# A change to a kernel

A Trainium2 kernel in raw Bass. Each change is traced through the code before it is run; then its result is given, and at the end why.

## The inputs

From the reference program:

~~~python
D_MODEL = 1024
BATCH = 1
SEQ = 512
DEPTH = 2
DEC_BATCH = 1
DEC_SEQ = 32
PAST_LEN = 512
CHUNK = 64
N_MIXERS = 2
N_GLA = (DEPTH + 1) // 2
N_DIFF = DEPTH // 2
GLA_HEADS = 4
GLA_DK = D_MODEL // 2 // GLA_HEADS
GLA_DV = D_MODEL // GLA_HEADS
GLA_RANK = 16
GLA_TAU = 16.0
GLA_IN = 2 * GLA_HEADS * GLA_DK + 2 * GLA_HEADS * GLA_DV + GLA_RANK
DIFF_HEADS = D_MODEL // 128
DIFF_HD = 64
DIFF_DV = 2 * DIFF_HD
DIFF_IN = DIFF_HEADS * (4 * DIFF_HD + DIFF_DV)
Q_BLOCK = 128
D_FF = 2816
CONV_W = 3
EPS = 1e-6
kernel_name = 'hybrid_gla_diffattn_convffn_stream_step'
~~~

The reference program's inputs, by name, type and shape:

~~~text
x_prompt: float32 [1, 512, 1024]
x_sample: float32 [1, 32, 1024]
state_gla: float32 [1, 1, 4, 128, 256]
cache_diff_k: float32 [1, 1, 512, 8, 2, 64]
cache_diff_v: float32 [1, 1, 512, 8, 128]
state_ffn_conv: float32 [2, 1, 2, 5632]
c_prompt: float32 [1, 1024]
c_sample: float32 [1, 1024]
norm_mix: float32 [2, 1024]
norm_ffn: float32 [2, 1024]
w_ada: float32 [2, 1024, 6144]
b_ada: float32 [2, 6144]
gla_w_in: float32 [1, 1024, 3088]
gla_w_alpha: float32 [1, 16, 512]
gla_b_alpha: float32 [1, 512]
gla_norm: float32 [1, 256]
gla_w_out: float32 [1, 1024, 1024]
diff_w_in: float32 [1, 1024, 3072]
diff_q_norm: float32 [1, 64]
diff_k_norm: float32 [1, 64]
diff_lambda: float32 [1, 4, 64]
diff_norm: float32 [1, 128]
diff_w_out: float32 [1, 1024, 1024]
ffn_w_in: float32 [2, 1024, 5632]
ffn_conv_w: float32 [2, 3, 5632]
ffn_conv_b: float32 [2, 5632]
ffn_w_out: float32 [2, 2816, 1024]
~~~

## The kernel

This version passes the check below. Parts that the changes do not touch are left out, as marked.

~~~python
import math
from contextlib import ExitStack
import concourse.bass as bass
from concourse import mybir
F32 = mybir.dt.float32
F32R = mybir.dt.float32r
BF16 = mybir.dt.bfloat16
U32 = mybir.dt.uint32
ALU = mybir.AluOpType
ACT = mybir.ActivationFunctionType
AX_X = mybir.AxisListType.X
P = 128
# ... lines 13 to 18 left out
TP, TS = 512, 32
T = TP + TS
# ... lines 21 to 34 left out
DH, HD = 8, 64
EV = 2 * HD
NPAIR = DH // 2
SCALE = HD ** -0.5
# ... lines 39 to 55 left out
VEC = {}
# ... lines 57 to 61 left out
NVEC = _n
VEC_NOW = VEC["conv"][0]
CST = {}
_n = 0
for _name, _k in [("ident", P), ("sel", 2), ("cmask", P), ("bones", P), ("selm", 2 * TS), ("fold", TS), ("smask", TS), ("isc0", 1), ("isc1", 1)]:
    CST[_name] = (_n, _k)
    _n += _k
NCST = _n
CST_NOW = CST["cmask"][0]
# ... lines 71 to 115 left out
    bank, prev = [], []
# ... lines 117 to 153 left out
U_BANK, U_PREV, U_EVAC = place_units()
head_bank = lambda p, idx: 6 if (p == 0 and idx in (1, 3)) or (p and idx == 5) else 7
# ... lines 156 to 191 left out
PIECE_COLS = {None: slice(0, T), 0: slice(0, HALF), 1: slice(HALF, T)}
# ... lines 193 to 244 left out
def hybrid_stream_step(nc, A, O):
    ctx = ExitStack()
    with ctx:
# ... lines 248 to 251 left out
        ps = ctx.enter_context(nc.psum_tensor("ps", [P, 8, 512], F32))
# ... lines 253 to 262 left out
        cst = sb("cst", [P, NCST])
        vec = sb("vec", [P, NVEC])
        ones = sb("ones", [P, P])
        eps = sb("eps", [P, 1])
# ... lines 267 to 269 left out
        sq = sb("sq", [P, 2, T])
# ... lines 271 to 298 left out
        alT = sb("alT", [HD + 2 * RANK + 1, HALF], c=g)
        w_alpha = sb("w_alpha", [HD + 2 * RANK + 1, NQ], c=g)
# ... lines 301 to 324 left out
        lam_in = sb("lam_in", [P, 4, HD], c=d)
# ... lines 326 to 334 left out
        sqq = sb("sqq", [P, 2, T], c=d)
# ... lines 336 to 343 left out
        cpart = lambda name: cst[:, CST[name][0]:CST[name][0] + CST[name][1]]
        vpart = lambda name: vec[:, VEC[name][0]:VEC[name][0] + VEC[name][1]]
        ident, cmask, sel, bones, selm, fold, smask = (cpart(x) for x in ("ident", "cmask", "sel", "bones", "selm", "fold", "smask"))
# ... lines 347 to 362 left out
        sq_flat = sq[:, :, :].rearrange("p a t -> p (a t)")
        c_gla = [a_part[:, :, :].rearrange("p a b -> p (a b)"), sq_flat[:, 0:D]]
        prod_gla = oT[:, KT - 2:KT, :].rearrange("p k t -> p (k t)")[:, 0:D]
        def product_at(i):
            b, c, _, _ = RIDER_AT[i]
            return b, slice(c, c + BC)
        x_squares = [sq_pro[:, i, :] for i in range(5)] + [sq[:, 0, :], sq[:, 1, :], acc[:, :]]
        ada_pairs = lambda ap: ap[:, 0, 0:2 * KT].rearrange("p (t k) g -> p t k g", t=2)
        first_half, second_half = slice(0, KT * BC // 2), slice(KT * BC // 2, KT * BC)
        score_bank = lambda gu: 2 + 2 * (gu % 2)
        vec_in, cst_in, conv_in, masks_in = sem("vec_in"), sem("cst_in"), sem("conv_in"), sem("masks_in")
# ... lines 374 to 392 left out
        ada_mm_ok, ada_part_ok, ada_sel_ok, ada_ok = sem("ada_mm_ok"), sem("ada_part_ok"), sem("ada_sel_ok"), sem("ada_ok")
        sq_ok, acc_ok, sums_ok, rstd_ok = sem("sq_ok"), sem("acc_ok"), sem("sums_ok"), sem("rstd_ok")
        xs_ok, h_hi_ok, h_ok = sem("xs_ok"), sem("h_hi_ok"), sem("h_ok")
        dve_step, act_step = sem("dve_step"), sem("act_step")
        aw_hi_ok, aw_ok, alow_ok, al_one, alT_ok, att_zero = (sem(x) for x in ("aw_hi_ok", "aw_ok", "alow_ok", "al_one", "alT_ok", "att_zero"))
        logit_ok, lsp_ok, logit_out, b_ok, exp_ok, qkd_ok = (sem(x) for x in (
            "logit_ok", "lsp_ok", "logit_out", "b_ok", "exp_ok", "qkd_ok"))
        kd_turned, kd_out, att_ok, att_out = (sem(x) for x in ("kd_turned", "kd_out", "att_ok", "att_out"))
        u_ok, s_ok, o_ok, o_out, o_root, on_ok, on_turned, gated = (sem(x) for x in (
            "u_ok", "s_ok", "o_ok", "o_out", "o_root", "on_ok", "on_turned", "gated"))
        up_ok, conv_ok, silu_ok, prod_ok, act_hi_ok, act_ok = (sem(x) for x in (
            "up_ok", "conv_ok", "silu_ok", "prod_ok", "act_hi_ok", "act_ok"))
        lam_ok, lam_exp, lam_done = sem("lam_ok"), sem("lam_exp"), sem("lam_done")
        hsum_ok, hlog_ok, hinv_ok, heads_ok = (sem(x) for x in ("hsum_ok", "hlog_ok", "hinv_ok", "heads_ok"))
        sc_ok, mx_ok, p_ok, a_ok, a_turned, a_out, av_ok, av_out = (sem(x) for x in (
            "sc_ok", "mx_ok", "p_ok", "a_ok", "a_turned", "a_out", "av_ok", "av_out"))
        ort_ok, od_ok, od_turned, od_hi_ok, od_out = (sem(x) for x in ("ort_ok", "od_ok", "od_turned", "od_hi_ok", "od_out"))
        freed = lambda u: (evac_a if on_act(u) else evac_d, U_EVAC[u])
        block = ctx.enter_context(nc.Block())
        @block.sync
        def _(sp):
            def load(n):
                if n >= NB:
                    return
                if LOW_PREV[n] is not None:
                    sp.wait_ge(unit_done, LAST_U[LOW_PREV[n]] + 1)
                m = block_kt(n) * BC
                sp.dma_start(low_cols(w_raw, n, 0, m), A["wst"][n, :, 0:m]).then_inc(w_in[loaded_at(n)[0]], 16)
            def raw_load(m):
                if m not in RAW_AFTER:
                    return
                i = RAW_AFTER[m]
                if i:
                    sp.wait_ge(unit_done, LAST_U[RAW_FREED[i]] + 1)
                sp.dma_start(v_raw[:, :], A["wst"][ROW_BLOCKS[i]]).then_inc(v_raw_in, 16)
            def ada_load(i):
                sp.dma_start(a_pro[:, i, :, :], A["ada_p"][i].rearrange("p (k c) -> p k c", c=BC)).then_inc(pro_in[i], 16)
            def state_in(h):
                if h < GH:
                    if h >= 2:
                        sp.wait_ge(s_ok, 3 * (h - 2) + 3)
                    sp.dma_start(S_in[:, h % 2, :], A["state_gla"][:, h, :]).then_inc(s_in[h % 2], 16)
            def state_out(h):
                sp.wait_ge(s_ok, 3 * h + 3)
                for grp in range(2):
                    sp.dma_start(O[2 + grp][0, 0, h], S_out[:, h % 2, grp, :]).then_inc(s_stored[h % 2], 16)
            sp.dma_start(vec[:, 0:VEC_NOW], A["vec"][:, 0:VEC_NOW]).then_inc(vec_in, 16)
            sp.dma_start(cst[:, 0:CST_NOW], A["cst"][:, 0:CST_NOW]).then_inc(cst_in, 16)
            for i in range(4):
                sp.dma_start(xT[:, 2 * i:2 * i + 2, :], A["xT"][:, 2 * i:2 * i + 2, :]).then_inc(x_in[i], 16)
            ada_load(0)
            sp.dma_start(w_raw[:, 0, first_half], A["wst"][0, :, first_half]).then_inc(first_in, 16)
            sp.dma_start(aw[:, :, :], A["aw"]).then_inc(aw_in, 16)
            ada_load(1)
            for i in range(2, 5):
                ada_load(i)
            sp.dma_start(w_raw[:, 0, second_half], A["wst"][0, :, second_half]).then_inc(w_in[0], 16)
            for i in range(5, NPRO):
                ada_load(i)
            load(1)
            for r in (0, HD):
                sp.dma_start(w_alpha[r:r + 2 * RANK + 1, :], A["w_alpha"]).then_inc(gla_in, 16)
            sp.dma_start(scan0[:, :], A["scan0"]).then_inc(gla_in, 16)
            load(2)
            sp.dma_start(cst[:, CST_NOW:NCST], A["cst"][:, CST_NOW:NCST]).then_inc(masks_in, 16)
            sp.dma_start(vec[:, VEC_NOW:NVEC], A["vec"][:, VEC_NOW:NVEC]).then_inc(conv_in, 16)
            state_in(0)
            state_in(1)
            raw_load(2)
            for n in range(3, NB):
                load(n)
                raw_load(n)
                done = BL[n - 3]
                if done[0] == "r":
                    h = done[1]
                    if h < GH - 1:
                        state_out(h)
                        state_in(h + 2)
                if done == ("gout", 0):
                    state_out(GH - 1)
                if done == ("up", 1, 3, 1) or done == ("up", 0, 3, 1):
                    pass
                if done == ("down", 0, 2, 0) or done == ("down", 1, 2, 0):
                    l = done[1]
                    sp.wait_ge(up_ok, (l + 1) * 2 * FT)
                    sp.dma_start(O[8][l], new_conv[:, :, :]).then_inc(nc_stored, 16)
                if done == ("down", 0, 3, 3):
                    sp.wait_ge(act_ok, FT)
                    sp.wait_ge(nc_stored, 16)
                    sp.dma_start(lam_in[:, :, :], A["lam"].partition_broadcast(P)).then_inc(lam_loaded, 16)
            for m in range(KT):
                sp.wait_ge(evac_d, U_EVAC[FIRST_U[BN[("down", 1, 3, m // 2)]] + 2 * (m % 2) + 1])
                sp.dma_start(O[0][:, m, :], xT[:, m, :]).then_inc(out_done, 16)
            sp.wait_ge(out_done, 16 * KT)
            sp.wait_ge(nc_stored, 16 * DEPTH)
            for i in range(2):
                sp.wait_ge(s_stored[i], 16 * GH)
                sp.wait_ge(k_stored[i], 16 * NPAIR // 2)
                sp.wait_ge(v_stored[i], 24 * NPAIR)
        @block.gpsimd
        def _(pool):
            pool.memset(ones[:, :], 1.0).then_inc(const_ok, 1)
            pool.memset(eps[:, :], EPS).then_inc(const_ok, 1)
            def row_load(n):
                for t in range(2):
                    if n:
                        pool.wait_ge(arow_ok, 4 * (n - 1) + 2 * (t + 1))
                    if n < len(GLA_RIDERS):
                        pool.dma_start(a_raw[:, t, 0:D], A["ada_g"][n, t]).then_inc(a_in[t], 16)
                    else:
                        pool.dma_start(a_raw[:, t, :], A["ada_r"][n - len(GLA_RIDERS), t]).then_inc(a_in[t], 16)
            def sum_tiles(which):
                for m, half in ACC_PIECES[which]:
# ... lines 506 to 511 left out
                    first = sq[:, 0, c] if m == 1 else acc[:, c]
                    pool.tensor_tensor(acc[:, c], first, sq[:, m % 2, c], ALU.add).then_inc(acc_ok, 1)
            def cache_in(p):
                if p >= 2:
                    pool.wait_ge(av_ok, NU * (p - 2) + NU)
                pool.dma_start(kcT[:, p % 2], A["kcT"][:, 2 * p:2 * p + 2, :]).then_inc(kc_in[p % 2], 16)
                pool.dma_start(vc[:, p % 2], A["vc"][p]).then_inc(kc_in[p % 2], 16)
# ... lines 519 to 521 left out
            def values_out(p):
                pool.wait_ge(evac_d, U_EVAC[LAST_U[BN[("dv", p)]]])
                c = slice(p * BC, (p + 1) * BC)
# ... lines 525 to 535 left out
            for grp in range(2):
                pool.dma_start(c_gla[grp], A["c_row"][grp:grp + 1].partition_broadcast(P)).then_inc(crow_in, 16)
# ... lines 538 to 544 left out
            pool.dma_start(c_row[:, :, 0:D], A["c_row"].partition_broadcast(P)).then_inc(crow_in, 16)
# ... lines 546 to 563 left out
            pool.dma_start(c_row[:, :, 0:D], A["c_row"].partition_broadcast(P)).then_inc(crow_in, 16)
# ... lines 565 to 568 left out
        def _(pe):
            mm = pe.matmul
            def three(out, lhs_hi, lhs_lo, rhs_hi, rhs_lo, first, last):
                mm(out, lhs_hi, rhs_hi, start=first, stop=False)
                mm(out, lhs_hi, rhs_lo, start=False, stop=False)
                return mm(out, lhs_lo, rhs_hi, start=False, stop=last)
            def unit_terms(u, k):
# ... lines 576 to 578 left out
                if kind == "doutB":
                    c, s = slice(t % 2 * P, (t % 2 + 1) * P), slice(half * HALF, (half + 1) * HALF)
# ... lines 581 to 585 left out
                c = slice(t * P, (t + 1) * P)
                if kind == "down":
                    s = slice(0, HALF) if half == 0 else slice(HALF, W)
                    x_hi, x_lo = act_hi[:, BL[n][2] % 2, k, s], act_lo[:, BL[n][2] % 2, k, s]
                elif kind == "doutA":
                    s = slice(half * HALF, (half + 1) * HALF)
                    x_hi, x_lo = od_hi[:, k, s], od_lo[:, k, s]
                else:
                    s = slice(half * HALF, (half + 1) * HALF)
# ... lines 595 to 599 left out
            def sample_rows(u):
# ... lines 601 to 604 left out
                for k in range(KT):
                    j = k % 4
                    ins = mm(ps[TS * j:TS * (j + 1), U_BANK[u], 0:BC], x[:, k, :], v_raw[:, k * BC:(k + 1) * BC],
# ... lines 608 to 646 left out
            def ada_mm(i):
                pe.wait_ge(pro_in[i], 16)
                src = lambda k: a_pro[:, i, k, :]
# ... lines 650 to 652 left out
                for k in range(KT):
                    j = k % 4
                    ins = mm(ps[32 * j:32 * j + 32, b, c], c_st[:, k, :], src(k), start=(k < 4), stop=(k >= 4), skip_group_check=True)
                ins.then_inc(ada_mm_ok, 1)
            def ada_sel(i):
                pe.wait_ge(ada_part_ok, i + 1)
                _, _, b, c = RIDER_AT[i]
                for t in range(2):
                    ins = mm(ps[:, b, c + 2 * t:c + 2 * t + 2], a_part[:, i % 4, t * P:(t + 1) * P], sel[:, :], start=True, stop=True)
                ins.then_inc(ada_sel_ok, 1)
            def column_sums(src, first, last):
                for half in range(2):
                    ins = mm(ps[:, 4 + half, 0:HALF], ones[:, :], src[:, half * HALF:(half + 1) * HALF], start=first, stop=last)
                return ins
            def keep_warm(n, bank):
                for _ in range(n):
                    mm(ps[:, bank, 0:P], ident, ident, start=True, stop=True)
            def stats(which, half):
                c = PIECE_COLS[half]
                pe.wait_ge(acc_ok, acc_at(which, KT - 2, half))
                mm(ps[:, 4 + half, 0:HALF], ones[:, :], acc[:, c], start=True, stop=False)
                pe.wait_ge(sq_ok, sq_at(which, KT - 1, half))
                mm(ps[:, 4 + half, 0:HALF], ones[:, :], sq[:, (KT - 1) % 2, c], start=False, stop=True).then_inc(sums_ok, 1)
# ... lines 676 to 699 left out
            def first_tile(k, turned=None, piece=None):
                us = block_units(("qk", 0))
                cols = [slice(half * HALF, (half + 1) * HALF) for half in range(2)]
# ... lines 703 to 709 left out
                for u in us:
                    out, wh, wl, xh, xl = unit_terms(u, k)
                    mm(out, wh, xh, start=(k == 0), stop=False)
# ... lines 713 to 716 left out
                for half in range(2):
                    mm(ps[0:2 * RANK, 4 + half, 0:HALF], aw_hl[:, k, :], h_hi[:, k, cols[half]], start=(k == 0), stop=False)
# ... lines 719 to 722 left out
                for u in us:
                    out, wh, wl, xh, xl = unit_terms(u, k)
                    mm(out, wl, xh, start=False, stop=False)
                if piece is not None:
                    ada_mm(piece)
                pe.wait_ge(h_ok, k + 1)
                for u in us:
                    out, wh, wl, xh, xl = unit_terms(u, k)
                    ins = mm(out, wh, xl, start=False, stop=(k == KT - 1))
                    if k == KT - 1:
                        ins.then_inc(unit_done, 1)
                for half in range(2):
                    ins = mm(ps[0:2 * RANK, 4 + half, 0:HALF], aw_hl[:, k, :], h_lo[:, k, cols[half]], start=False, stop=(k == KT - 1))
# ... lines 736 to 739 left out
            for n in WARM_COLS:
                for k in range(6):
                    mm(ps[:, 3, 0:n], h_lo[:, 0, k * 16:k * 16 + P], h_lo[:, 0, 0:n], start=True, stop=True)
            pe.wait_ge(cst_in, 16)
# ... lines 744 to 755 left out
            def gate_logits(h):
# ... lines 757 to 763 left out
                for half in range(2):
                    r = slice(half * HD, half * HD + 2 * RANK + 1)
                    ins = mm(ps[:, 2 + half, 0:HALF], w_alpha[r, h * DK:(h + 1) * DK], alT[r, :], start=True, stop=True)
                ins.then_inc(logit_ok, 1)
            def keys_and_scores(h):
# ... lines 769 to 774 left out
                for j in range(4):
                    ins = mm(ps[TS * j:TS * (j + 1), 6, 0:P], kd[:, s, TP:T], ident, start=True, stop=True)
                ins.then_inc(kd_turned, 1)
                for r in range(NPR):
                    for c in range(2):
                        t = slice(r * P + c * CHUNK, r * P + (c + 1) * CHUNK)
                        mm(ps[c * CHUNK:(c + 1) * CHUNK, 3, t], ke[:, s, t], qe[:, s, t], start=True, stop=True)
                for j in range(4):
                    ins = mm(ps[TS * j:TS * (j + 1), 6, P:P + TS], ke[:, s, TP:T], qe[:, s, TP:T], start=True, stop=True)
                ins.then_inc(att_ok, 1)
            def state_terms(h, pair):
# ... lines 786 to 793 left out
                for r in (2 * pair, 2 * pair + 1):
                    for c in range(2):
                        e = slice(c * CHUNK, (c + 1) * CHUNK)
                        ins = mm(ps[:, 4 + c, (r % 2) * DV:(r % 2 + 1) * DV], kd_r[e, r * P:(r + 1) * P], v_r[e, s, r, :], start=True, stop=True)
                ins.then_inc(u_ok, 1)
            def outputs(h, r, b):
                s = h % 2
                if r < NPR:
                    for c in range(2):
                        e = slice(c * CHUNK, (c + 1) * CHUNK)
                        t = slice(r * P + c * CHUNK, r * P + (c + 1) * CHUNK)
                        mm(ps[e, b, 0:DV], att[e, t], v_r[e, s, r, :], start=True, stop=False, skip_group_check=True)
                    for c in range(2):
                        n = 2 * r + c
                        if n:
                            ins = mm(ps[c * CHUNK:(c + 1) * CHUNK, b, 0:DV], qe[:, s, n * CHUNK:(n + 1) * CHUNK], SB[:, n - 1, :],
                                     start=False, stop=True, skip_group_check=True)
                else:
                    mm(ps[0:TS, b, 0:DV], att_s[:, :], v_r[:, s, NPR, :], start=True, stop=False, skip_group_check=True)
                    ins = mm(ps[0:TS, b, 0:DV], qe[:, s, TP:T], S_in[:, s, :], start=False, stop=True, skip_group_check=True)
# ... lines 814 to 821 left out
            def gla_slot(h):
# ... lines 823 to 853 left out
                mm(ps[:, 3 if last else 4, 0:DV], kd_s[:, :], v_r[:, s, NPR, :], start=True, stop=True).then_inc(u_ok, 1)
# ... lines 855 to 861 left out
            gate_logits(0)
            units(v0[1:])
            for h in range(GH):
                gla_slot(h)
            pe.wait_ge(s_ok, 3 * GH)
            first_block(("gout", 0), 1, range(0, 4))
            turn_outputs(GH - 1, (4, 5, 6))
            first_block(("gout", 0), 1, range(4, 8))
            units(block_units(("gout", 1)))
            us = pair_units(("gout", 2))
            units(us[0:5])
            stats(1, 0)
            units(us[5:8])
            def ffn(l):
                for kind, c in FFN_ORDER:
                    if kind == "down":
                        pe.wait_ge(act_ok, l * FT + C0[c] + CH[c])
                    for b in range(CH[c] if kind == "up" else D // BC):
                        name = (kind, l, c, b)
                        if name in PAIR_OF and kind == "up":
                            first_pair(1 + 2 * l, name)
                        elif name == QUAD[0]:
                            units(QUAD_UNITS[0:10])
                            stats(2, 0)
                            units(QUAD_UNITS[10:16])
                        elif name not in PAIRED and name not in QUAD:
                            units(block_units(name))
            ffn(0)
            def head_sums(p, idx):
                if p >= NPAIR:
                    return
                n, which, piece = 6 * p + idx, idx // 3, idx % 3
                src = (sq, sqq)[which]
                us = block_units((("dk", "dq")[which], p))
                pe.wait_ge(*freed(us[1 if piece == 0 else 3]))
                if p == 0 and idx < 5:
                    if idx >= 2:
                        pe.wait_ge(hlog_ok, idx - 1)
                else:
                    pe.wait_ge(hlog_ok, n)
                if idx == 0:
                    if p >= 2:
                        pe.wait_ge(od_out, 3 * (p - 1))
                    if p:
                        pe.wait_ge(av_out, NU * (p - 1))
                if p and idx == 5:
                    pe.wait_ge(a_out, NU * (p - 1) + NU - 2)
                rhs = src[:, piece, 0:TP] if piece < 2 else src[:, :, TP:T]
                mm(ps[:, head_bank(p, idx), 0:TP if piece < 2 else 2 * TS], bones, rhs, start=True, stop=True).then_inc(hsum_ok, 1)
            def turn_heads(p, part, bank):
                if part == 0:
                    pe.wait_ge(od_ok, p + 1)
                    pe.wait_ge(hlog_ok, min(6 * p + 12, 6 * NPAIR))
                elif bank == 7:
                    pe.wait_ge(od_out, 3 * p + part)
                if part < 2:
                    for r in range(NPR):
                        ins = pe.transpose(ps[:, bank, r * P:(r + 1) * P], od_rows[:, p % 2, r, part * EV:(part + 1) * EV], ident)
                else:
                    ins = pe.transpose(ps[:, bank, 0:2 * TS], od_s[:, p % 2, :], ident[0:2 * TS, 0:2 * TS])
                ins.then_inc(od_turned, 1)
            def scores(gu):
                p, i = divmod(gu, NU)
                if p >= NPAIR:
                    return
                j, r = UNIT_ORDER[i]
                s = p % 2
                b = score_bank(gu)
                if gu >= 2:
                    pe.wait_ge(p_ok, gu - 1)
                pe.wait_ge(heads_ok, 6 * p + 3 + (3 if j is None else j + 1))
                if j is None:
                    pe.wait_ge(kc_in[s], 32 * (p // 2 + 1))
                    for jj in range(2):
                        for c in range(2):
                            e = slice(c * HD, (c + 1) * HD)
                            q = 32 * (2 * jj + c)
                            mm(ps[q:q + TS, b, :], qT[e, s, jj, TP:T], kcT[e, s, jj, :], start=True, stop=True)
                    for jj in range(2):
                        for c in range(2):
                            e = slice(c * HD, (c + 1) * HD)
                            q = 32 * (2 * jj + c)
                            ins = mm(ps[q:q + TS, b + 1, 0:TS], qT[e, s, jj, TP:T], kT[e, s, jj, TP:T], start=True, stop=True)
                else:
                    nk = (r + 1) * P
                    for c in range(2):
                        e = slice(c * HD, (c + 1) * HD)
                        ins = mm(ps[:, b + c, 0:nk], qT[e, s, j, r * P:(r + 1) * P], kT[e, s, j, 0:nk], start=True, stop=True)
                ins.then_inc(sc_ok, 1)
            def turn_weights(gu):
                p, i = divmod(gu, NU)
                j, r = UNIT_ORDER[i]
                s = gu % 2
                pe.wait_ge(a_ok, gu + 1)
                free = gu if gu and value_bank(gu - 1) == 6 else gu - 1
                if free > 0:
                    pe.wait_ge(av_out, free)
                if i == NU - 2 and p < NPAIR - 1:
                    pe.wait_ge(hlog_ok, 6 * p + 12)
                if j is None:
                    keys = pr[:, s].rearrange("p c n -> p (c n)")
                    for b in range(NPAST):
                        mm(ps[:, 6, b * 2 * TS:(b + 1) * 2 * TS], keys[:, b * P:(b + 1) * P], selw[:, p % 2, :], start=True, stop=True)
                    for q in range(4):
                        ins = mm(ps[TS * q:TS * (q + 1), 6, NPAST * 2 * TS:(NPAST + 1) * 2 * TS], keys[:, PAST:PAST + TS], selw[:, p % 2, :],
# ... lines 967 to 971 left out
            def values(gu):
# ... lines 973 to 977 left out
                if b6 == 7:
                    pe.wait_ge(av_out, gu)
                    pe.wait_ge(hlog_ok, min(6 * p + (11 if i == NU - 3 else 12), 6 * NPAIR))
# ... lines 981 to 984 left out
                if j is None:
                    for b in range(NPAST + 1):
                        for jj in range(2):
                            e = slice(jj * EV, (jj + 1) * EV)
                            v = vc[:, s, b, e] if b < NPAST else vd[:, s, NPR, e]
                            ins = mm(ps[jj * TS:(jj + 1) * TS, 6, 0:EV], aT[:, gu % 2, b * 2 * TS + jj * TS:b * 2 * TS + (jj + 1) * TS], v,
                                     start=(b == 0), stop=(b == NPAST), skip_group_check=True)
                    for jj in range(2):
                        ins = mm(ps[jj * TS:(jj + 1) * TS, 6, EV:2 * EV], fold, vd[:, s, NPR, jj * EV:(jj + 1) * EV], start=True, stop=True,
                                 skip_group_check=True)
                else:
                    for b in range(r + 1):
                        ins = mm(ps[:, b6, 0:EV], aT[:, gu % 2, b * P:(b + 1) * P], vd[:, s, b, j * EV:(j + 1) * EV], start=(b == 0), stop=(b == r))
# ... lines 998 to 1009 left out
            for p in range(NPAIR):
                last = p == NPAIR - 1
                todo = diff_fill(p)
                for i in range(NU):
# ... lines 1014 to 1017 left out
                    for idx in NORM_FIRST.get(i, []):
                        head_sums(p + 1, idx)
# ... lines 1020 to 1023 left out
                    for idx in NORM_THEN.get(i, []):
                        head_sums(p + 1, idx)
# ... lines 1026 to 1038 left out
        def _(act):
# ... lines 1040 to 1053 left out
            def square(which, m, half=None):
# ... lines 1055 to 1063 left out
                A_(sq[:, m % 2, c] if which else x_squares[m], xT[:, m, c], ACT.Square).then_inc(sq_ok, 1)
# ... lines 1065 to 1070 left out
            def root(which):
                act.wait_ge(sums_ok, which + 1)
                hv = acc[:, :].rearrange("p (a t) -> p a t", a=2)
                step.then(A_(hv, ps[:, 4:6, 0:HALF], ACT.Ln, bias=eps[:, :], scale=1.0 / D))
                A_(acc[:, :], acc[:, :], ACT.Exp, scale=-0.5).then_inc(rstd_ok, 1)
            def half_root(which, half):
                act.wait_ge(sums_ok, sums_at(which, half))
                c = PIECE_COLS[half]
                step.then(A_(acc[:, c], ps[:, 4 + half, 0:HALF], ACT.Ln, bias=eps[:, :], scale=1.0 / D))
                A_(acc[:, c], acc[:, c], ACT.Exp, scale=-0.5).then_inc(rstd_ok, 1)
            def half_modulated(which, half, ks):
                l, sub = which // 2, which % 2
                for k in ks:
                    act.wait_ge(xs_ok, XS_BASE[which] + KT * half + k + 1)
                    for grp, c in ((0, slice(0, HALF)),) if half == 0 else ((0, slice(HALF, TP)), (1, slice(TP, T))):
                        ins = A_(h_hi[:, k, c], sq[:, k % 2, c], ACT.Identity, bias=ada[:, l, 3 * sub * KT + k, grp:grp + 1])
                    ins.then_inc(h_hi_ok, 1)
            def part(i):
                act.wait_ge(ada_mm_ok, i + 1)
                if i >= 4:
                    act.wait_ge(ada_sel_ok, i - 3)
                b, c = product_at(i)
                act.copy(a_part[:, i % 4, :], ps[:, b, c]).then_inc(ada_part_ok, 1)
            def modulated(which, k):
                l, sub = which // 2, which % 2
                act.wait_ge(xs_ok, KT * which + k + 1)
                for grp, c in ((0, slice(0, TP)), (1, slice(TP, T))):
                    ins = A_(h_hi[:, k, c], sq[:, k % 2, c], ACT.Identity, bias=ada[:, l, 3 * sub * KT + k, grp:grp + 1])
                ins.then_inc(h_hi_ok, 1)
            def output_hi(src, k):
                act.copy(h_hi[:, k, :], src[:, k, :]).then_inc(h_hi_ok, 1)
            def evacuate(u, then_split=True):
                n, t, half = UNITS[u]
                kind = BL[n][0]
                if kind not in ACT_KINDS:
                    if u == LAST_U[n] and then_split:
                        split(n + 2)
                    return
                act.wait_ge(unit_done, u + 1)
                b = U_BANK[u]
                s = slice((half or 0) * HALF, ((half or 0) + 1) * HALF)
                if kind == "qk":
                    A_(qk[:, BL[n][1] % 2, t, s], ps[:, b, 0:HALF], ACT.Identity, scale=DK ** -0.5 if t == 0 else 1.0).then_inc(evac_a, 1)
                elif kind == "r":
                    if t == 0 and half == 0 and BL[n][1] >= 2:
                        act.wait_ge(gated, BL[n][1] - 1)
                    A_(rT[:, BL[n][1] % 2, t, s], ps[:, b, 0:HALF], ACT.Silu).then_inc(evac_a, 1)
                elif kind in ("dk", "dq"):
                    p = BL[n][1]
                    squares, dst, gain_ = (sq, kT, k_gain) if kind == "dk" else (sqq, qT, st[:, 0:1])
                    if t == 0 and half == 0 and p:
                        act.wait_ge(heads_ok, 6 * p - (3 if kind == "dk" else 0))
                        if p >= 2:
                            act.wait_ge(sc_ok, NU * (p - 1))
                            if kind == "dk":
                                act.wait_ge(k_stored[p % 2], 16 * (p // 2))
                    A_(squares[:, t, s], ps[:, b, 0:HALF], ACT.Square)
                    A_(dst[:, p % 2, t, s], ps[:, b, 0:HALF], ACT.Identity, scale=gain_).then_inc(evac_a, 1)
                if u == LAST_U[n] and then_split:
                    split(n + 2)
            def evacuate_all(us):
                for u in us:
                    evacuate(u)
            act.wait_ge(vec_in, 16)
            act.wait_ge(c_zero, 1)
            A_(c_st[:, :, 0:2], c_vec, ACT.Silu).then_inc(c_ok, 1)
            act.wait_ge(const_ok, 2)
            ready_root()
            for k in range(KT):
                square(0, k)
            root(0)
            part(0)
            act.wait_ge(first_in, 16)
            act.copy(w_hi[:, 0, first_half], w_raw[:, 0, first_half]).then_inc(first_hi_ok, 1)
            act.wait_ge(aw_in, 16)
            act.copy(aw_hl[:, :, 0:RANK], aw[:, :, :]).then_inc(aw_hi_ok, 1)
            modulated(0, 0)
            part(1)
            modulated(0, 1)
            part(2)
            modulated(0, 2)
            part(3)
            modulated(0, 3)
            part(4)
            act.wait_ge(w_in[0], 16)
            act.copy(w_hi[:, 0, second_half], w_raw[:, 0, second_half]).then_inc(w_hi_ok, 1)
            modulated(0, 4)
            part(5)
            modulated(0, 5)
            part(6)
            modulated(0, 6)
            part(7)
            act.wait_ge(w_in[1], 16)
            act.copy(w_hi[:, 1, first_half], w_raw[:, 1, first_half]).then_inc(next_hi_ok, 1)
            modulated(0, 7)
            act.copy(w_hi[:, 1, second_half], w_raw[:, 1, second_half]).then_inc(w_hi_ok, 1)
            def gates(h):
                if h >= GH:
                    return
                act.wait_ge(logit_ok, h + 1)
                hv = lambda ap: ap.rearrange("p (a t) -> p a t", a=2)
                step.then(A_(hv(t1[:, :]), ps[:, 2:4, 0:HALF], ACT.Abs))
                step.then(A_(t1[:, :], t1[:, :], ACT.Exp, scale=-1.0))
                A_(t1[:, :], t1[:, :], ACT.Ln, bias=1.0).then_inc(lsp_ok, 1)
            def decays(h):
                if h >= GH:
                    return
                s = h % 2
                act.wait_ge(b_ok, h + 1)
                if h >= 2:
                    act.wait_ge(o_ok, NR * (h - 1))
                A_(dec[:, s, 0:NCH], bb[:, 0:TP].rearrange("p (c t) -> p c t", t=CHUNK)[:, :, CHUNK - 1], ACT.Exp, scale=1.0 / TAU)
                A_(dec[:, s, NCH:NCH + 1], bb[:, T - 1:T], ACT.Exp, scale=1.0 / TAU)
                A_(qe[:, s, :], bb[:, :], ACT.Exp, scale=1.0 / TAU)
                A_(ke[:, s, :], bb[:, :], ACT.Exp, scale=-1.0 / TAU)
                A_(kd[:, s, :], t1[:, :], ACT.Exp, scale=-1.0 / TAU).then_inc(exp_ok, 1)
# ... lines 1187 to 1195 left out
            def gla_slot(h):
# ... lines 1197 to 1234 left out
                A_(o_ss[:, 0:NPR], o_ss[:, 0:NPR], ACT.Ln, bias=eps[:, :], scale=1.0 / DV)
                step.then(A_(o_ss[0:TS, NPR:NR], o_ss[0:TS, NPR:NR], ACT.Ln, bias=eps[0:TS, :], scale=1.0 / DV))
                A_(o_rt[:, 0:NPR], o_ss[:, 0:NPR], ACT.Exp, scale=-0.5)
                A_(o_rt[0:TS, NPR:NR], o_ss[0:TS, NPR:NR], ACT.Exp, scale=-0.5).then_inc(o_root, 1)
# ... lines 1239 to 1241 left out
            act.copy(alT[HD:HD + 2 * RANK, :], ps[0:2 * RANK, 5, 0:HALF]).then_inc(alT_ok, 1)
# ... lines 1243 to 1321 left out
            def ffn(l):
# ... lines 1323 to 1328 left out
                for kind, c in FFN_ORDER:
                    if kind == "down":
                        if l == 0 and c == 3:
                            squares_of_quad()
                            continue
                        for b in range(D // BC):
                            split(BN[(kind, l, c, b)] + 2)
                        continue
                    if c >= 2:
                        act.wait_ge(unit_done, LAST_U[BN[("down", l, c - 2, 3)]] + 1)
                    for b in range(CH[c]):
                        n = BN[(kind, l, c, b)]
                        j = b % 2
                        for t in range(2):
                            ft = j * FT + C0[c] + 2 * (b // 2) + t
                            u0, u1 = BU[n][2 * t:2 * t + 2]
                            x = up[:, t, :]
                            if BL[n] not in PAIR_OF:
                                head_in(u0, t, l, tile)
                            elif t == 0:
                                head_in(u0, 0, l, tile)
                                head_in(BU[n][2], 1, l, tile)
                            act.wait_ge(unit_done, u1 + 1)
                            b1 = ps[:, U_BANK[u1], :]
                            act.copy(x[:, 2 + HALF:2 + TP], b1[:, 0:PB])
                            act.copy(x[:, TP + 4:T + 4], b1[:, PB:HALF])
                            act.copy(x[:, TP + 2:TP + 4], conv_c[:, 6 * l + 4:6 * l + 6, ft])
                            ends = b1[:, PB - 2:PB - 2 + 2 * TS].rearrange("p (g t) -> p g t", g=2)[:, :, 0:2]
                            act.copy(new_conv[:, ft, :].rearrange("p (g t) -> p g t", g=2), ends).then_inc(evac_a, 1)
                            act.wait_ge(evac_a, U_EVAC[u1])
                            A_(cv1[:, t, :], x[:, 0:W], ACT.Identity, scale=conv_c[:, 6 * l, ft:ft + 1],
                               bias=conv_c[:, 6 * l + 3, ft:ft + 1]).then_inc(up_ok, 1)
                            tile += 1
                            if t == (0 if BL[n] in PAIR_OF else 1):
                                split(n + 2)
                            if j:
                                act.wait_ge(conv_ok, 2 * l + 2 + tile)
                                A_(cv[:, 1, t, :], cv[:, 1, t, :], ACT.Silu).then_inc(silu_ok, 1)
                                gates_done += 1
                                act.wait_ge(prod_ok, gates_done)
                                act.copy(act_hi[:, c % 2, 2 * (b // 2) + t, :], cv[:, 0, t, :]).then_inc(act_hi_ok, 1)
                        ub += 1
            ffn(0)
            def head_norms(p, idx):
                if p >= NPAIR:
                    return
                n, which, piece = 6 * p + idx, idx // 3, idx % 3
                act.wait_ge(hsum_ok, n + 1)
                if piece < 2:
                    x, y = (sq, sqq)[which][:, piece, 0:TP], ps[:, head_bank(p, idx), 0:TP]
                else:
                    x, y = (sq, sqq)[which][:, :, TP:T], ps[:, head_bank(p, idx), 0:2 * TS].rearrange("p (j t) -> p j t", j=2)
                A_(x, y, ACT.Ln, bias=eps[:, :], scale=1.0 / HD).then_inc(hlog_ok, 1)
                act.wait_ge(hlog_ok, n + 1)
                A_(x, x, ACT.Exp, scale=-0.5).then_inc(hinv_ok, 1)
            def exps(gu):
                p, i = divmod(gu, NU)
                if p >= NPAIR:
                    return
                j, r = UNIT_ORDER[i]
                s, b = gu % 2, score_bank(gu)
                act.wait_ge(mx_ok, gu + 1)
                if gu >= 2:
                    act.wait_ge(a_turned, gu - 1)
                if j is None:
                    x = pr[:, s].rearrange("p c n -> p (c n)")
                    A_(x[:, 0:PAST], ps[:, b, :], ACT.Exp, bias=nmx[:, s, 2:3], accum_out=den[:, s, 0:1])
                    A_(x[:, PAST:PAST + TS], ps[:, b + 1, 0:TS], ACT.Exp, bias=nmx[:, s, 2:3],
                       accum_out=den[:, s, 1:2]).then_inc(p_ok, 1)
                else:
                    nk = (r + 1) * P
                    for c in range(2):
                        ins = A_(pr[:, s, c, 0:nk], ps[:, b + c, 0:nk], ACT.Exp, bias=nmx[:, s, c:c + 1], accum_out=den[:, s, c:c + 1])
                    ins.then_inc(p_ok, 1)
            def values_out(gu):
                p, i = divmod(gu, NU)
                j, r = UNIT_ORDER[i]
                act.wait_ge(av_ok, gu + 1)
                if p >= 2 and i == 0:
                    act.wait_ge(od_turned, 3 * p - 3)
                if gu:
                    act.wait_ge(av_out, gu)
                o = p % 2
                if j is None:
                    if p >= 2:
                        act.wait_ge(v_stored[p % 2], 48 * (p // 2))
                    act.copy(od_s[:, o, :], ps[0:2 * TS, 6, 0:EV])
                    act.copy(vfs[:, o, :], ps[0:2 * TS, 6, EV:2 * EV])
                    A_(osq[0:2 * TS, :], ps[0:2 * TS, 6, 0:EV], ACT.Square, accum_out=oss[0:2 * TS, o, 8:9]).then_inc(av_out, 1)
                else:
                    w = inv[:, gu % 4, 0:1]
                    A_(od_rows[:, o, r, j * EV:(j + 1) * EV], ps[:, value_bank(gu), 0:EV], ACT.Identity, scale=w)
                    A_(osq[:, :], ps[:, value_bank(gu), 0:EV], ACT.Square, scale=w, accum_out=oss[:, o, 4 * j + r:4 * j + r + 1]).then_inc(av_out, 1)
            def output_roots(p):
                o = p % 2
                act.wait_ge(av_out, NU * p + NU)
                A_(oss[:, o, 0:8], oss[:, o, 0:8], ACT.Ln, bias=eps[:, :], scale=1.0 / EV)
                step.then(A_(oss[0:2 * TS, o, 8:9], oss[0:2 * TS, o, 8:9], ACT.Ln, bias=eps[0:2 * TS, :], scale=1.0 / EV))
                A_(ort[:, o, 0:8], oss[:, o, 0:8], ACT.Exp, scale=-0.5)
                A_(ort[0:2 * TS, o, 8:9], oss[0:2 * TS, o, 8:9], ACT.Exp, scale=-0.5).then_inc(ort_ok, 1)
            def heads_turned(p, part_, bank):
                act.wait_ge(od_turned, 3 * p + part_ + 1)
                hi, k = (od_hi, 2 * p) if p < NPAIR - 1 else (h_hi, KA)
                if part_ < 2:
                    A_(hi[:, k + part_, 0:TP], ps[:, bank, :], ACT.Identity, scale=st[:, 1:2]).then_inc(od_hi_ok, 1)
                else:
                    A_(hi[:, k:k + 2, TP:T], ps[:, bank, 0:2 * TS].rearrange("p (j t) -> p j t", j=2), ACT.Identity,
                       scale=st[:, 1:2]).then_inc(od_hi_ok, 1)
# ... lines 1437 to 1452 left out
            for p in range(NPAIR):
                last = p == NPAIR - 1
                todo = diff_fill(p)
                for i in range(NU):
# ... lines 1457 to 1459 left out
                    for idx in NORM_FIRST.get(i, []):
                        head_norms(p + 1, idx)
# ... lines 1462 to 1471 left out
                    for idx in NORM_THEN.get(i, []):
                        head_norms(p + 1, idx)
# ... lines 1474 to 1505 left out
        def _(dve):
# ... lines 1507 to 1519 left out
            def ada_add(i):
                dve.wait_ge(ada_sel_ok, i + 1)
                _, _, bank, c = RIDER_AT[i]
                bias = b_ada[:, 0, 0:2 * KT].rearrange("p (t k) -> p t k", t=2)[:, :, i, None].broadcast_to([P, 2, 2])
                TT(ada_pairs(ada)[:, :, i, :], ps[:, bank, c:c + 4].rearrange("p (t g) -> p t g", g=2), bias, ALU.add).then_inc(ada_ok, 1)
# ... lines 1525 to 1547 left out
            def gla_biases():
                dve.wait_ge(arow_ok, GLA_ROWS_DONE)
                t = slice(2 * GLA_RIDERS[0], 2 * GLA_RIDERS[-1] + 2)
# ... lines 1551 to 1563 left out
            def scaled(which, k, rms):
                if k >= 2:
                    dve.wait_ge(h_ok, NORM_H[which] + k - 1)
                for grp, c in ((0, slice(0, TP)), (1, slice(TP, T))):
                    ins = STT(out=sq[:, k % 2, c], in0=xT[:, k, c], scalar=gain[:, k, grp:grp + 1], in1=rms[grp], op0=ALU.mult, op1=ALU.mult)
                ins.then_inc(xs_ok, 1)
            def modulated_lo(which, k):
                l, sub = which // 2, which % 2
                dve.wait_ge(h_hi_ok, NORM_H[which] + k + 1)
                for grp, c in ((0, slice(0, TP)), (1, slice(TP, T))):
                    ins = STT(out=h_lo[:, k, c], in0=sq[:, k % 2, c], scalar=ada[:, l, 3 * sub * KT + k, grp:grp + 1], in1=f32(h_hi[:, k, c]),
                              op0=ALU.add, op1=ALU.subtract)
                ins.then_inc(h_ok, 1)
            def half_scaled(which, half, k):
                if k >= 2:
                    dve.wait_ge(h_ok, NORM_H[which] + KT * half + k - 1)
                for grp, c in ((0, slice(0, HALF)),) if half == 0 else ((0, slice(HALF, TP)), (1, slice(TP, T))):
                    ins = STT(out=sq[:, k % 2, c], in0=xT[:, k, c], scalar=gain[:, k, grp:grp + 1], in1=acc[:, c], op0=ALU.mult, op1=ALU.mult)
                ins.then_inc(xs_ok, 1)
            def half_tiles(which, half, ks):
                l, sub = which // 2, which % 2
                for k in ks:
# ... lines 1586 to 1591 left out
                    for grp, c in ((0, slice(0, HALF)),) if half == 0 else ((0, slice(HALF, TP)), (1, slice(TP, T))):
                        ins = STT(out=h_lo[:, k, c], in0=sq[:, k % 2, c], scalar=ada[:, l, 3 * sub * KT + k, grp:grp + 1], in1=f32(h_hi[:, k, c]),
# ... lines 1594 to 1645 left out
            def output_lo(src, stage, k):
                dve.wait_ge(h_hi_ok, H_BASE[stage] + k + 1)
                TT(h_lo[:, k, :], src[:, k, :], f32(h_hi[:, k, :]), ALU.subtract).then_inc(h_ok, 1)
# ... lines 1649 to 1669 left out
            def stream_unit(u, m, half, gate_row, junk_cols, u_before):
# ... lines 1671 to 1674 left out
                src = ps[:, U_BANK[u], :]
                pieces = [(0, 0, HALF, 0)] if half == 0 else [(0, HALF, TP, 0), (1, TP, T, PB + junk_cols)]
                for grp, c0, c1, at in pieces:
                    ins = STT(out=xT[:, m, c0:c1], in0=src[:, at:at + c1 - c0], scalar=ada[:, l, (gate_row % 6) * KT + m, grp:grp + 1],
# ... lines 1679 to 1697 left out
            dve.wait_ge(vec_in, 16)
# ... lines 1699 to 1920 left out
            def heads_normalised(p, idx):
                if p >= NPAIR:
                    return
                n, which, piece = 6 * p + idx, idx // 3, idx % 3
                dve.wait_ge(hinv_ok, n + 1)
                x, y = (kT, qT)[which][:, p % 2], (sq, sqq)[which]
                if piece < 2:
                    TT(x[:, piece, 0:TP], x[:, piece, 0:TP], y[:, piece, 0:TP], ALU.mult).then_inc(heads_ok, 1)
# ... lines 1929 to 2008 left out
            for p in range(NPAIR):
                last = p == NPAIR - 1
                todo = diff_fill(p)
                for i in range(NU):
# ... lines 2013 to 2018 left out
                    for idx in NORM_FIRST.get(i, []):
                        heads_normalised(p + 1, idx)
# ... lines 2021 to 2037 left out
                    for idx in NORM_THEN.get(i, []):
                        heads_normalised(p + 1, idx)
# ... lines 2040 to 2064 left out
def _layout(inputs):
# ... lines 2066 to 2068 left out
    A = {}
    x = np.concatenate([f("x_prompt")[0], f("x_sample")[0]], axis=0)
    A["xT"] = np.ascontiguousarray(x.reshape(T, KT, P).transpose(2, 1, 0))
    tiles = lambda w: w.reshape(-1, P, w.shape[1]).transpose(1, 0, 2).reshape(P, -1)
# ... lines 2073 to 2101 left out
    A["wst"] = wst
    A["aw"] = np.ascontiguousarray(gw[:, 2 * NQ + 2 * NV:].reshape(KT, P, RANK).transpose(1, 0, 2))
    A["w_alpha"] = np.concatenate([f("gla_w_alpha")[0], f("gla_w_alpha")[0], f("gla_b_alpha")], axis=0)
    A["ada_p"] = np.ascontiguousarray(f("w_ada")[0, :, 0:2 * D].reshape(KT, P, 2, KT, P).transpose(3, 1, 0, 2, 4).reshape(NPRO, P, KT * BC))
    A["c_row"] = np.concatenate([f("c_prompt"), f("c_sample")], axis=0)
    rows = np.zeros((len(FFN_RIDERS + LAST_RIDERS), 2, P, DC), np.float32)
    for n, i in enumerate(FFN_RIDERS + LAST_RIDERS):
        l, b = ADA_ORDER[i]
        for t in range(2):
            e = slice(b * BC + t * P, b * BC + (t + 1) * P)
            rows[n, t, :, 0:D] = f("w_ada")[l][:, e].T
            rows[n, t, :, D] = f("b_ada")[l, e]
    A["ada_r"] = rows
    A["ada_g"] = np.stack([f("w_ada")[0][:, i * BC:(i + 1) * BC].T.reshape(2, P, D) for i in GLA_RIDERS])
    vec = np.zeros((P, NVEC), np.float32)
    def put(name, a):
        c0, k = VEC[name]
        vec[:, c0:c0 + k] = a
# ... lines 2120 to 2131 left out
    A["vec"] = vec
    cst = np.zeros((P, NCST), np.float32)
    part = lambda name: cst[:, CST[name][0]:CST[name][0] + CST[name][1]]
    row = np.arange(P)
    part("ident")[:] = np.eye(P)
    part("cmask")[:] = (row[:, None] <= row[None, :]) & (row[:, None] // CHUNK == row[None, :] // CHUNK)
    for q in range(2):
        part("sel")[q::32, q] = 1.0
        part("bones")[q * HD:(q + 1) * HD, q * HD:(q + 1) * HD] = 1.0
# ... lines 2141 to 2144 left out
    A["cst"] = cst
# ... lines 2146 to 2148 left out
    A["scan0"] = scan0
    A["state_gla"] = np.ascontiguousarray(f("state_gla")[0, 0].transpose(1, 0, 2))
    A["kcT"] = np.ascontiguousarray(f("cache_diff_k")[0, 0].reshape(PAST, DH, EV).transpose(2, 1, 0))
    A["vc"] = np.ascontiguousarray(f("cache_diff_v")[0, 0].reshape(NPAST, P, NPAIR, BC).transpose(2, 1, 0, 3))
    A["lam"] = np.ascontiguousarray(f("diff_lambda")[0])
    return A
def kernel(**inputs):
# ... lines 2156 to 2172 left out
    k = out[4].transpose(2, 1, 0).reshape(T, DH, 2, HD)
# ... lines 2174 to 2177 left out
~~~

## The check

Each version is built for the chip and then run in the instruction-level simulator with its race detector on. The run must end, and the outputs must be finite and agree with the reference within bounds. A version can fail by a data race, a semaphore race, a deadlock, NaN or inf, wrong values, a read of memory that it has not written, or a refusal by the build. The simulator fills memory that was never written with NaN and refuses most reads of bytes that still belong to an earlier tile.

## Change 1, to the kernel above

~~~diff
--- before.py
+++ after.py
@@ -906,8 +906,16 @@
                         pe.wait_ge(av_out, NU * (p - 1))
                 if p and idx == 5:
                     pe.wait_ge(a_out, NU * (p - 1) + NU - 2)
-                rhs = src[:, piece, 0:TP] if piece < 2 else src[:, :, TP:T]
-                mm(ps[:, head_bank(p, idx), 0:TP if piece < 2 else 2 * TS], bones, rhs, start=True, stop=True).then_inc(hsum_ok, 1)
+                b = head_bank(p, idx)
+                if piece < 2:
+                    for q in range(2):
+                        c = slice(q * TP // 2, (q + 1) * TP // 2)
+                        for a in range(2):
+                            e, o = slice(a * HD, (a + 1) * HD), slice((a ^ q) * HD, ((a ^ q) + 1) * HD)
+                            ins = mm(ps[o, b, c], bones[e, e], src[e, piece, c], start=True, stop=True)
+                else:
+                    ins = mm(ps[:, b, 0:2 * TS], bones, src[:, :, TP:T], start=True, stop=True)
+                ins.then_inc(hsum_ok, 1)
             def turn_heads(p, part, bank):
                 if part == 0:
                     pe.wait_ge(od_ok, p + 1)
@@ -1375,10 +1383,13 @@
                 n, which, piece = 6 * p + idx, idx // 3, idx % 3
                 act.wait_ge(hsum_ok, n + 1)
                 if piece < 2:
-                    x, y = (sq, sqq)[which][:, piece, 0:TP], ps[:, head_bank(p, idx), 0:TP]
+                    x, y, c = (sq, sqq)[which][:, piece, 0:TP], ps[:, head_bank(p, idx), 0:TP], slice(TP // 2, TP)
+                    A_(x[:, 0:TP // 2], y[:, 0:TP // 2], ACT.Ln, bias=eps[:, :], scale=1.0 / HD)
+                    A_(x[0:HD, c], y[HD:P, c], ACT.Ln, bias=eps[0:HD, :], scale=1.0 / HD)
+                    A_(x[HD:P, c], y[0:HD, c], ACT.Ln, bias=eps[HD:P, :], scale=1.0 / HD).then_inc(hlog_ok, 1)
                 else:
                     x, y = (sq, sqq)[which][:, :, TP:T], ps[:, head_bank(p, idx), 0:2 * TS].rearrange("p (j t) -> p j t", j=2)
-                A_(x, y, ACT.Ln, bias=eps[:, :], scale=1.0 / HD).then_inc(hlog_ok, 1)
+                    A_(x, y, ACT.Ln, bias=eps[:, :], scale=1.0 / HD).then_inc(hlog_ok, 1)
                 act.wait_ge(hlog_ok, n + 1)
                 A_(x, x, ACT.Exp, scale=-0.5).then_inc(hinv_ok, 1)
             def exps(gu):
~~~

### Trace

1. The diff, hunk by hunk.
- Hunk 1, `head_sums` on TensorE: for `piece < 2` one 128×128 matmul with `bones` over 512 columns becomes four 64×64 matmuls over 256 columns each, into PSUM bank `b = head_bank(p, idx)` (6 or 7). Piece 2 is unchanged. `hsum_ok` is incremented by the last matmul. Touches `sq`, `sqq`, `bones`.
- Hunk 2, `head_norms` on ScalarE: for `piece < 2` one `Ln` becomes three, two of them reading and writing different partition halves. `hlog_ok` is incremented by the last. Touches `sq`/`sqq`, `eps`, the same bank.

2. The four matmuls by hand, with `TP // 2 = 256` and `HD = 64`.
- q=0, a=0: c = 0:256, e = 0:64, o = 0:64. Row tile 0, output partitions 0-63.
- q=0, a=1: c = 0:256, e = 64:128, o = 64:128. Row tile 64, output partitions 64-127.
- q=1, a=0: c = 256:512, e = 0:64, o = 64:128 (`0 ^ 1 = 1`). Row tile 0, output partitions 64-127.
- q=1, a=1: c = 256:512, e = 64:128, o = 0:64 (`1 ^ 1 = 0`). Row tile 64, output partitions 0-63.
The pattern is the same on every trip; only the bank moves. For p=0: idx 0 gives bank 7, idx 1 bank 6, idx 3 bank 6, idx 4 bank 7. For p=1 and p=3: idx 0, 1, 3 and 4 all give bank 7, since only `p and idx == 5` selects 6.

3. Are the values right, if ordering is set aside? `part("bones")[q * HD:(q + 1) * HD, q * HD:(q + 1) * HD] = 1.0` makes `bones[e, e]` a 64×64 block of ones for both a. Each matmul sums the 64 partitions `e` of `src[e, piece, c]` onto all 64 partitions of `o`. Columns 0:256 match the old product. In columns 256:512 the sums of rows 0-63 sit in partitions 64-127 and those of rows 64-127 in partitions 0-63. Hunk 2 undoes the swap: `A_(x[0:HD, c], y[HD:P, c], ...)` and `A_(x[HD:P, c], y[0:HD, c], ...)`. The three writes cover x fully: 128×256 plus twice 64×256. The arithmetic is preserved.

4. Do the written-bits spoil anything? All four matmuls carry `start=True, stop=True`. The third clears the bits of bank b on quadrants 2-3, where the second wrote columns 0:256. Clearing touches bits and not data, and no matmul here accumulates, so the second result stays readable. The four outputs cover all of `ps[:, b, 0:512]`, so ScalarE reads no unwritten word.

5. Are the operands legal? `bones[e, e]` and `src[e, piece, c]` both start at partition 0 or both at 64, and the output starts at 0 or 64, which fits the tile positions. The width of 256 fp32 stays inside one bank. On ScalarE the input half and output half differ in start partition. The kernel already holds `act.copy(alT[HD:HD + 2 * RANK, :], ps[0:2 * RANK, 5, 0:HALF])`, which shows a shift from partition 0 to 64 building. The shift from 64 to 0 has no printed precedent, and the Trainium skill does not say. The bias slices `eps[0:HD, :]` and `eps[HD:P, :]` follow the output partitions, while the input starts on the other half; whether a bias must match the input's start is also not stated there. `eps` is written on all 128 partitions by `pool.memset(eps[:, :], EPS)` and covered by `act.wait_ge(const_ok, 2)`. This leaves a small chance of a build refusal.

6. Do the semaphore counts hold? Each call of `head_sums` still adds 1 to `hsum_ok`, and each call of `head_norms` adds 1 to `hlog_ok`. For p=0, idx=0, ScalarE waits `hsum_ok >= 1`; for p=1, idx=4, n = 10 and the wait is 11; for p=3, idx=5, n = 23 and the wait is 24 = `6 * NPAIR`. The Trainium skill page "TensorE: Matmul & The Clock Gate" states that matmuls complete in program order, so the increment on the fourth matmul covers the first three. The waits that compare against `hlog_ok` are unaffected.

7. Does `Exp` on x wait for all three `Ln`? `act.wait_ge(hlog_ok, n + 1)` follows the third, and the ScalarE queue is strict FIFO. The three write disjoint pieces of x and read only PSUM and `eps`, so none depends on another. The in-place overwrite of `sq` comes after `act.wait_ge(hsum_ok, n + 1)`, by which point all four matmuls have read their slices. The reuse of the bank by the next `head_sums` sits behind `pe.wait_ge(hlog_ok, n)`, or `idx - 1` with alternating banks for p=0. These close.

8. Do the four matmuls conflict with each other in the bank? The table of step 2 by quadrant:
- Quadrants 0-1 of bank b: matmul 1 (row tile 0, columns 0:256) and matmul 4 (row tile 64, columns 256:512).
- Quadrants 2-3 of bank b: matmul 2 (row tile 64, columns 0:256) and matmul 3 (row tile 0, columns 256:512).
Matmuls 2 and 3 are issued back to back, with no `wait_ge` and no `then_inc` between them; the only increment is `ins.then_inc(hsum_ok, 1)` after the loop. They use different row tiles and different column ranges of one bank on the same partitions 64-127. The Trainium skill page "PSUM — Partial Sum Buffer" states that different row tiles cannot write one bank at the same time, that software must synchronise them, and that two TensorE writes from different row tiles of one tiling mode into one bank and quadrant raise the collision error. Disjoint columns do not help, since the unit of collision is bank by quadrant. Program order of start and end does not keep them apart either: matmuls on different row tiles run concurrently, a few nanoseconds apart.

9. Does the passing code show this pattern to be tolerated? `state_terms` sends row tile c to bank `4 + c`, `gate_logits` sends `r` to bank `2 + half`, and the prompt branch of `scores` sends `e` to bank `b + c`. The sample branch of `scores` puts both row tiles into bank b but on separate quadrants `q = 32 * (2 * jj + c)`. In `outputs`, `ps[e, b, 0:DV]` pairs each row tile with its own partitions. Among these 64-row tiled writes none puts two row tiles into one bank and quadrant back to back. The `a ^ q` swap introduces exactly that, first at p=0, idx=0 in bank 7.

10. Weighing. Values, counts, coverage and cross-engine waits close in steps 3, 4, 6 and 7. A build refusal of the partition-shifted `Ln` would come first in time but rests on no stated rule. The conflict of step 8 is present in the instruction stream on every call with `piece < 2`, on every schedule: matmuls 2 and 3, and likewise 1 and 4, write one bank and quadrant from row tiles 0 and 64 with nothing ordering them. The forecast is a PSUM bank conflict reported as a data race at the first `head_sums` call, with a pass possible only if the detector accepts queue order across row tiles.

Verdict before the run: it fails with a data race (chance of passing: 27 in 100).

### Result

The version failed with a data race.

~~~text
PsumBankConflict: PSUM bank conflict (core 0): PE WRITE(ps) and the earlier PE WRITE(ps) both use PSUM bank 7, partitions 64-95, and nothing orders them: the earlier instruction is PE instruction #5290 and engine PE is only synchronized with PE instructions through #5261. PSUM collision: two Tensor Engine matmuls from different row tiles (stationary operands at SBUF partitions 64 and 0, tiling mode 64x64) write the same PSUM bank quadrant (partitions 64-127 and 64-127) without ordering. The PE array runs different row tiles of one tiling mode concurrently; on trn2 this is NRT error 1004 (PSUM_COLLISION) at 4 or more fp32 columns per matmul and silently wrong sums at 1-2 columns.
Prior Instruction I-6412 :  PE Matmult out=[dt.float32@ps_set+265728:[[4096, 64], [1, 256]]] in=[dt.float32@sq_set+69632:[[1088, 64], [1, 256]], dt.float32@cst_set+33346:[[516, 64], [1, 64]]] start_tensor_calc=True stop_tensor_calc=True tile_size=(64, 64) tile_position=(64, 64) 
Current Instruction I-6413 :  PE Matmult out=[dt.float32@ps_set+265984:[[4096, 64], [1, 256]]] in=[dt.float32@sq_set+256:[[1088, 64], [1, 256]], dt.float32@cst_set+258:[[516, 64], [1, 64]]] start_tensor_calc=True stop_tensor_calc=True tile_size=(64, 64) tile_position=(0, 64) 
~~~

## Trying a fix

Step 8 found this fault. I-6412 is its matmul 2 (`tile_position=(64, 64)`) and I-6413 its matmul 3 (`(0, 64)`), both in bank 7, partitions 64-127. The slice `o` built from `a ^ q` pairs them. A repair must give each row tile its own output partitions; the `Ln` reads must follow.

~~~diff
--- before.py
+++ after.py
@@ -912,6 +912,6 @@
                         c = slice(q * TP // 2, (q + 1) * TP // 2)
                         for a in range(2):
-                            e, o = slice(a * HD, (a + 1) * HD), slice((a ^ q) * HD, ((a ^ q) + 1) * HD)
-                            ins = mm(ps[o, b, c], bones[e, e], src[e, piece, c], start=True, stop=True)
+                            e = slice(a * HD, (a + 1) * HD)
+                            ins = mm(ps[e, b, c], bones[e, e], src[e, piece, c], start=True, stop=True)
                 else:
                     ins = mm(ps[:, b, 0:2 * TS], bones, src[:, :, TP:T], start=True, stop=True)
@@ -1386,6 +1386,6 @@
                     x, y, c = (sq, sqq)[which][:, piece, 0:TP], ps[:, head_bank(p, idx), 0:TP], slice(TP // 2, TP)
                     A_(x[:, 0:TP // 2], y[:, 0:TP // 2], ACT.Ln, bias=eps[:, :], scale=1.0 / HD)
-                    A_(x[0:HD, c], y[HD:P, c], ACT.Ln, bias=eps[0:HD, :], scale=1.0 / HD)
-                    A_(x[HD:P, c], y[0:HD, c], ACT.Ln, bias=eps[HD:P, :], scale=1.0 / HD).then_inc(hlog_ok, 1)
+                    A_(x[0:HD, c], y[0:HD, c], ACT.Ln, bias=eps[0:HD, :], scale=1.0 / HD)
+                    A_(x[HD:P, c], y[HD:P, c], ACT.Ln, bias=eps[HD:P, :], scale=1.0 / HD).then_inc(hlog_ok, 1)
                 else:
                     x, y = (sq, sqq)[which][:, :, TP:T], ps[:, head_bank(p, idx), 0:2 * TS].rearrange("p (j t) -> p j t", j=2)
~~~

Row tile 0 now writes only partitions 0-63 and row tile 64 only 64-127, so no quadrant of the bank receives both. The four 64x64 matmuls remain, and every sum lands on its own rows. No semaphore count or space total moves, and the partition-shifted `Ln` disappears. The remaining risk is a conflict with another tiled matmul in bank 6 or 7 later on, hidden by the early stop. A pass is likely. Chance of passing: 88 in 100.

The patched version passed the check.

The run confirms that the collision is gone and that the values agree; the patched version was not run on a chip. The patch cures the fault without added order: each row tile keeps its own partitions. Separate partitions were not the only possible repair, as the text before the patch has it: a wait between the conflicting matmuls or a separate bank for each row tile would also keep to the rule. It gives up the crossed array tiles and the partition-shifted `Ln` reads. Both column halves now use the same two tiles, so the split over `q` no longer serves a purpose. The feared later conflict in bank 6 or 7 did not appear.

## Why change 1 failed

The Trainium skill, "PSUM — Partial Sum Buffer", gives the rule that decides the case: TensorE writes from different row tiles of one tiling mode into one bank and quadrant need synchronisation, and disjoint columns do not lift it. Queue order does not supply it. Before the change, one matmul with `bones` used all 128 rows for a piece, so no second row tile existed. A chip would meet the fault too: at 256 fp32 columns the message gives error 1004.

The trace in hindsight. Step 8 decided it, and its table of row tile against quadrant holds. The doubt of step 5 is settled for the build only: it accepted the partition-shifted `Ln` and its bias slices, whose values were never checked, and the patched version no longer has the partition shift. The doubt of step 10 is settled too: the detector does not accept queue order across row tiles. Step 9's "first at p=0, idx=0" rested on left-out lines, since the printed loops call `head_sums(p + 1, idx)`; the message confirms bank 7, `sq` and piece 0, so p=0 is likely. The pair 1 and 4 was not reported, and the patched version parts it as well. That version still starts a second matmul with `start=True` in quadrants already written at other columns, and its values agree, in line with step 4.

To carry over. When a full-array matmul is split into row tiles, list for each piece the start partition of the stationary operand, the PSUM bank and the output quadrants. Two pieces from different row tiles of one tiling mode that share a bank and a quadrant need a wait or an explicit drain between them, even when their columns are disjoint; otherwise give each row tile its own quadrants or bank.
